# Staging of expert weights for experts 1, 2, 7 and 8: four half-slot buffers with per-half moves in place of two whole-slot buffers

A Trainium2 kernel in raw Bass, reviewed for correctness before it was run.

## The reference

~~~python
import jax, jax.numpy as jnp
from jax import lax
import numpy as np
D_MODEL = 1024
BATCH = 1
SEQ = 256
DEPTH = 1
HEAD_DIM = 64
DIL_GROUPS = ((128, 1), (512, 4), (2048, 16))
DIL_HEADS_PER_GROUP = 4
DIL_HEADS = DIL_HEADS_PER_GROUP * len(DIL_GROUPS)
DIL_OUT = DIL_HEADS_PER_GROUP * HEAD_DIM
SB_HEADS = 8
SB_OUT = SB_HEADS * HEAD_DIM
ROPE_THETA = 500000.0
ROPE_DIMS = HEAD_DIM // 4
Q_BLOCK = 128
N_EXPERTS = 32
TOP_K = 4
D_EXPERT = D_MODEL
SWIGLU_ALPHA = 1.702
SWIGLU_LIMIT = 7.0
MOE_BLOCK = 256
NORM_EPS = 1e-6
NEG_INF = -1e30
IN_COLS = 3 * DIL_HEADS * HEAD_DIM + 3 * SB_HEADS * HEAD_DIM + 2 * D_MODEL
kernel_name = "hybrid_dilated_stickbreaking_moe_layer"
def rms_norm(x, gain):
    xf = x.astype(jnp.float32)
    y = xf * lax.rsqrt(jnp.mean(xf * xf, axis=-1, keepdims=True) + NORM_EPS)
    return (y * gain.astype(jnp.float32)).astype(x.dtype)
def partial_rope(t, positions):
    half = ROPE_DIMS // 2
    inv_freq = ROPE_THETA ** (-(jnp.arange(half, dtype=jnp.float32) * 2.0 / ROPE_DIMS))
    ang = positions.astype(jnp.float32)[..., None] * inv_freq
    cos = jnp.cos(ang)[:, :, None, :]
    sin = jnp.sin(ang)[:, :, None, :]
    tr = t[..., :ROPE_DIMS].astype(jnp.float32)
    t1, t2 = tr[..., :half], tr[..., half:]
    rot = jnp.concatenate([t1 * cos - t2 * sin, t2 * cos + t1 * sin], axis=-1)
    return jnp.concatenate([rot.astype(t.dtype), t[..., ROPE_DIMS:]], axis=-1)
def dilated_group_attention(q, k, v, window, dilation):
    b, s, h, hd = q.shape
    r = dilation
    n_back = window // dilation
    length = s // r
    nb = -(-length // Q_BLOCK)
    lp = nb * Q_BLOCK
    def to_sub(t):
        t = t.reshape(b, length, r, h, hd).transpose(0, 2, 1, 3, 4)
        t = jnp.pad(t, ((0, 0), (0, 0), (0, lp - length), (0, 0), (0, 0)))
        return t.reshape(b, r, nb, Q_BLOCK, h, hd).astype(jnp.float32)
    def with_prev(t):
        prev = jnp.pad(t, ((0, 0), (0, 0), (1, 0), (0, 0), (0, 0), (0, 0)))[:, :, :-1]
        return jnp.concatenate([prev, t], axis=3)
    qs = to_sub(q)
    kc = with_prev(to_sub(k))
    vc = with_prev(to_sub(v))
    scores = jnp.einsum('brnqhd,brnkhd->brnhqk', qs, kc) * (hd ** -0.5)
    blk = jnp.arange(nb)[:, None, None]
    qi = jnp.arange(Q_BLOCK)[None, :, None] + Q_BLOCK
    ki = jnp.arange(2 * Q_BLOCK)[None, None, :]
    dist = qi - ki
    valid = (dist >= 0) & (dist <= n_back) & (blk * Q_BLOCK + ki - Q_BLOCK >= 0)
    scores = jnp.where(valid[None, None, :, None], scores, NEG_INF)
    m = jnp.max(scores, axis=-1, keepdims=True)
    p = jnp.exp(scores - m)
    den = jnp.sum(p, axis=-1)
    out = jnp.einsum('brnhqk,brnkhd->brnqhd', p, vc) / jnp.swapaxes(den, -1, -2)[..., None]
    lse = jnp.swapaxes(m[..., 0] + jnp.log(den), -1, -2)
    def from_sub(t):
        t = t.reshape((b, r, lp) + t.shape[4:])[:, :, :length]
        return jnp.swapaxes(t, 1, 2).reshape((b, s) + t.shape[3:])
    return from_sub(out), from_sub(lse)
def dilated_mixture(q, k, v):
    outs, lses = [], []
    for g, (window, dilation) in enumerate(DIL_GROUPS):
        sl = slice(g * DIL_HEADS_PER_GROUP, (g + 1) * DIL_HEADS_PER_GROUP)
        o, l = dilated_group_attention(q[:, :, sl], k[:, :, sl], v[:, :, sl], window, dilation)
        outs.append(o)
        lses.append(l)
    outs = jnp.stack(outs)
    alpha = jax.nn.softmax(jnp.stack(lses), axis=0)
    return jnp.sum(alpha[..., None] * outs, axis=0)
def stick_breaking_attention(q, k, v):
    b, s, h, hd = q.shape
    nb = s // Q_BLOCK
    qb = jnp.moveaxis(q.reshape(b, nb, Q_BLOCK, h, hd), 1, 0).astype(jnp.float32)
    kf = k.astype(jnp.float32)
    vf = v.astype(jnp.float32)
    key_idx = jnp.arange(s)
    def one_block(args):
        q_blk, i = args
        z = jnp.einsum('bqhd,bkhd->bhqk', q_blk, kf) * (hd ** -0.5)
        t = i * Q_BLOCK + jnp.arange(Q_BLOCK)
        causal = key_idx[None, :] < t[:, None]
        log_beta = jax.nn.log_sigmoid(z)
        log_not = jnp.where(causal, -jax.nn.softplus(z), 0.0)
        suffix = lax.cumsum(log_not, axis=3, reverse=True) - log_not
        weights = jnp.where(causal, jnp.exp(log_beta + suffix), 0.0)
        return jnp.einsum('bhqk,bkhd->bqhd', weights, vf)
    out = lax.map(one_block, (qb, jnp.arange(nb)))
    return jnp.moveaxis(out, 0, 1).reshape(b, s, h, hd)
def hybrid_mixer(h, positions, w_in, w_branch_a, w_branch_b, w_out):
    b, s, _ = h.shape
    widths = [DIL_HEADS * HEAD_DIM] * 3 + [SB_HEADS * HEAD_DIM] * 3 + [D_MODEL, D_MODEL]
    cuts = [int(v) for v in np.cumsum(widths)[:-1]]
    proj = h @ w_in
    qa, ka, va, qb, kb, vb, ga, gb = jnp.split(proj, cuts, axis=-1)
    qa = partial_rope(qa.reshape(b, s, DIL_HEADS, HEAD_DIM), positions)
    ka = partial_rope(ka.reshape(b, s, DIL_HEADS, HEAD_DIM), positions)
    va = va.reshape(b, s, DIL_HEADS, HEAD_DIM)
    ya = dilated_mixture(qa, ka, va).reshape(b, s, DIL_OUT).astype(h.dtype) @ w_branch_a
    yb = stick_breaking_attention(qb.reshape(b, s, SB_HEADS, HEAD_DIM),
                                  kb.reshape(b, s, SB_HEADS, HEAD_DIM),
                                  vb.reshape(b, s, SB_HEADS, HEAD_DIM)).reshape(b, s, SB_OUT).astype(h.dtype) @ w_branch_b
    merged = jax.nn.sigmoid(ga) * ya + jax.nn.sigmoid(gb) * yb
    return merged @ w_out
def clamped_swiglu(hu):
    x_glu = jnp.minimum(hu[..., ::2], SWIGLU_LIMIT)
    x_lin = jnp.clip(hu[..., 1::2], -SWIGLU_LIMIT, SWIGLU_LIMIT)
    return x_glu * jax.nn.sigmoid(SWIGLU_ALPHA * x_glu) * (x_lin + 1.0)
def moe_ffn(h, w_router, b_router, w_up, b_up, w_down, b_down):
    b, s, d = h.shape
    n_tok = b * s
    xf = h.reshape(n_tok, d)
    logits = (xf @ w_router + b_router).astype(jnp.float32)
    top_val, top_idx = lax.top_k(logits, TOP_K)
    top_w = jax.nn.softmax(top_val, axis=-1)
    n_assign = n_tok * TOP_K
    flat_e = top_idx.reshape(-1)
    flat_tok = jnp.arange(n_assign, dtype=jnp.int32) // TOP_K
    order = jnp.argsort(flat_e, stable=True)
    e_sorted = flat_e[order]
    counts = jnp.bincount(flat_e, length=N_EXPERTS)
    padded = (counts + MOE_BLOCK - 1) // MOE_BLOCK * MOE_BLOCK
    pad_end = jnp.cumsum(padded)
    pad_start = pad_end - padded
    start = jnp.cumsum(counts) - counts
    dest = pad_start[e_sorted] + jnp.arange(n_assign) - start[e_sorted]
    n_blocks = -(-n_assign // MOE_BLOCK) + N_EXPERTS
    n_slots = n_blocks * MOE_BLOCK
    tok_buf = jnp.full((n_slots,), n_tok, jnp.int32).at[dest].set(flat_tok[order])
    gate_buf = jnp.zeros((n_slots,), jnp.float32).at[dest].set(top_w.reshape(-1)[order])
    block_expert = jnp.minimum(jnp.searchsorted(pad_end, jnp.arange(n_blocks) * MOE_BLOCK, side='right'),
                               N_EXPERTS - 1)
    x_pad = jnp.concatenate([xf, jnp.zeros((1, d), xf.dtype)], axis=0)
    def expert_chunk(args):
        toks, e = args
        hu = x_pad[toks] @ w_up[e] + b_up[e]
        return clamped_swiglu(hu) @ w_down[e] + b_down[e]
    ys = lax.map(expert_chunk, (tok_buf.reshape(n_blocks, MOE_BLOCK), block_expert))
    ys = ys.reshape(n_slots, d).astype(jnp.float32) * gate_buf[:, None]
    out = jnp.zeros((n_tok + 1, d), jnp.float32).at[tok_buf].add(ys)[:n_tok]
    return out.reshape(b, s, d).astype(h.dtype)
def setup_inputs(seed: int = 0) -> dict:
    key = jax.random.key(seed)
    ks = jax.random.split(key, 24)
    def normal(k, shape, scale):
        return jax.random.normal(k, shape, jnp.float32) * scale
    L, D, E, F = DEPTH, D_MODEL, N_EXPERTS, D_EXPERT
    positions = (jnp.arange(SEQ, dtype=jnp.int32)[None, :]
                 + jax.random.randint(ks[2], (BATCH, 1), 0, 4096, dtype=jnp.int32))
    return {
        "x": normal(ks[0], (BATCH, SEQ, D), 1.0),
        "c": normal(ks[1], (BATCH, D), 1.0),
        "positions": positions,
        "ada_w": normal(ks[3], (L, D, 6 * D), D ** -0.5),
        "ada_b": normal(ks[4], (L, 6 * D), 0.01),
        "norm_mix_pre": 1.0 + normal(ks[5], (L, D), 0.05),
        "norm_mix_post": 1.0 + normal(ks[6], (L, D), 0.05),
        "norm_ffn_pre": 1.0 + normal(ks[7], (L, D), 0.05),
        "norm_ffn_post": 1.0 + normal(ks[8], (L, D), 0.05),
        "w_in": normal(ks[9], (L, D, IN_COLS), D ** -0.5),
        "w_branch_a": normal(ks[10], (L, DIL_OUT, D), DIL_OUT ** -0.5),
        "w_branch_b": normal(ks[11], (L, SB_OUT, D), SB_OUT ** -0.5),
        "w_out": normal(ks[12], (L, D, D), D ** -0.5),
        "w_router": normal(ks[13], (L, D, E), D ** -0.5),
        "b_router": normal(ks[14], (L, E), 0.01),
        "w_up": normal(ks[15], (L, E, D, 2 * F), D ** -0.5),
        "b_up": normal(ks[16], (L, E, 2 * F), 0.01),
        "w_down": normal(ks[17], (L, E, F, D), F ** -0.5),
        "b_down": normal(ks[18], (L, E, D), 0.01),
    }
def reference(x, c, positions, ada_w, ada_b, norm_mix_pre, norm_mix_post, norm_ffn_pre, norm_ffn_post,
              w_in, w_branch_a, w_branch_b, w_out, w_router, b_router, w_up, b_up, w_down, b_down):
    for layer in range(DEPTH):
        mod = (jax.nn.silu(c) @ ada_w[layer] + ada_b[layer]).astype(x.dtype)
        shift1, scale1, gate1, shift2, scale2, gate2 = jnp.split(mod[:, None, :], 6, axis=-1)
        h = rms_norm(x, norm_mix_pre[layer]) * (1.0 + scale1) + shift1
        y = hybrid_mixer(h, positions, w_in[layer], w_branch_a[layer], w_branch_b[layer], w_out[layer])
        x = (x + gate1 * rms_norm(y, norm_mix_post[layer])).astype(x.dtype)
        h = rms_norm(x, norm_ffn_pre[layer]) * (1.0 + scale2) + shift2
        y = moe_ffn(h, w_router[layer], b_router[layer], w_up[layer], b_up[layer], w_down[layer], b_down[layer])
        x = (x + gate2 * rms_norm(y, norm_ffn_post[layer])).astype(x.dtype)
    return x
_drawn_inputs = setup_inputs
def setup_inputs(seed=0):
    import zlib
    import numpy as np
    out = dict(_drawn_inputs(seed))
    spreads = {}
    factors = {'b_up': 8.0, 'b_down': 8.0}
    for name, (base, spread) in spreads.items():
        noise = np.random.default_rng([zlib.crc32(name.encode()), seed]).standard_normal(out[name].shape)
        drawn = base * np.exp(spread * noise) if base else spread * noise
        out[name] = __import__('jax').numpy.asarray(drawn.astype(out[name].dtype))
    for name, factor in factors.items():
        out[name] = (out[name] * factor).astype(out[name].dtype)
    return out
~~~

## The kernel before

This version passed the check below.

Parts that the change does not touch are left out, as marked.

~~~python
from contextlib import ExitStack
import numpy as np
import concourse.bass as bass
from concourse import mybir
ALU = mybir.AluOpType
ACT = mybir.ActivationFunctionType
F32 = mybir.dt.float32
I32 = mybir.dt.int32
AX_X = mybir.AxisListType.X
ds = bass.ds
P = 128
D = 1024
KT = D // P
T = 256
TT = T // P
HD = 64
NG, SLOTS = 3, 4
DIL_W = NG * SLOTS * HD
SB_H = 8
SB_W = SB_H * HD
QA, KA, VA = 0, DIL_W, 2 * DIL_W
QB = 3 * DIL_W
KB, VB = QB + SB_W, QB + 2 * SB_W
GA = QB + 3 * SB_W
GB = GA + D
HALF = 8
E = 32
TOPK = 4
F = 1024
FT = F // P
LIMIT, ALPHA = 7.0, 1.702
EPS = 1e-6
SCALE = HD ** -0.5
NEG = -1e30
CW = 512
DQ = D // 4
RING = 6
UP_BY_WAY = {1: 0, 2: 2, 7: 3, 8: 5}
DOWN_BY_WAY = {1: 1, 7: 4}
PASSES = [[(4, 0)], [(2, 0)], [(2, 0), (4, 64)], [(1, 0)],
          [(1, 0), (4, 128)], [(1, 0), (2, 128)], [(1, 0), (1, 128)]]
CLASS_FROM = [33, 65, 97, 129, 161, 193]
NC = len(PASSES)
QUARTERS = 4
BEHIND = (1, 2, 4, 3, 5, 6)
SPILLED = [0, 0, 0, 0, 1, 2, 4]
TURN_BANKS = [[6], [4], [4, 5], [4, 6], [4, 5, 6], [4, 5, 6], [4, 5, 6, 7]]
GATHER_BANKS = [(5, 7), (6, 7), (7, 6), (5, 7), (7, 3), (7, 3), (3, 2)]
FIRST_BANKS = (4, 5)
EXTRA_BANKS = [[], [], [], [], [4], [4], [4, 5]]
MAX_X = 2
DOWN_BANKS = [[[4]], [[5]], [[4], [5]], [[4, 6]], [[4, 5], [6]], [[4, 5], [6]], [[4, 5], [6, 7]]]
MAX_U, MAX_T, MAX_D = 8, 4, 4
TRI = 384
def up_units(k):
    out = []
    banks = [4, 5, 6, 7, 3, 2, 1, 0]
    for p, (G, _) in enumerate(PASSES[k]):
        each = 2 * F // G
        w = min(CW, each)
        for j in range(each // w):
            out.append((p, banks[len(out)], w, [g * each + j * CW for g in range(G)], j * CW // 2))
    return out
def down_tiles(k, p):
    each = KT // PASSES[k][p][0]
    return [(i % each, i // each) for i in range(FT)]
C_ID = 0
C_EPS = C_ID + P
C_SEL = C_EPS + 1
C_FREQ = C_SEL + 1
C_COLS = C_FREQ + HALF
R_ADAB, R_G = 0, 48
R_C = R_G + 4 * KT
R_N = R_C + KT
C_FIRST = C_COLS + R_N
C_ONE, C_LE, C_GE, C_ST, C_NG, C_IOTA = (C_FIRST + i * P for i in range(6))
C_MASK = C_IOTA + T
C_I32 = C_MASK + NG * P + NG * T
C_I64 = C_I32 + P
C_STACK = C_I64 + P
C_RANK = C_STACK + E
C_NUM = C_RANK + E
C_W = C_NUM + 1
LATE_W = CW + DQ + KT * E + E
# ... lines 85 to 120 left out
class Units:
# ... lines 122 to 128 left out
    def wait_free(self, eng, name):
        b, n = self.place[name]
        if not isinstance(n, int) or n > 0:
            eng.wait_ge(self.free[b], n)
    def wait_full(self, eng, name):
        b, n = self.place[name]
        eng.wait_ge(self.full[b], n + 1)
    def wait_read(self, eng, name):
        b, n = self.place[name]
        eng.wait_ge(self.free[b], n + 1)
def layer_kernel(nc, a, out):
    ctx = ExitStack()
    with ctx:
        def sb(name, width, dt=F32, rows=P):
            return ctx.enter_context(nc.sbuf_tensor(name, [rows, width], dt))
        def sem(name):
            return ctx.enter_context(nc.semaphore(name))
        ring = sb("ring", RING * KT * CW)
        cst = sb("cst", C_W)
        x_res = sb("x_res", TT * D)
        area = sb("area", TT * D + KT * T + 14848 + 2048)
        yaT = sb("yaT", 2 * T)
        grow = sb("grow", D)
        late = sb("late", LATE_W)
        mod = sb("mod", 48)
        small = sb("small", 96)
        rope = sb("rope", 6 * TT * HALF)
        pos_i = sb("pos_i", TT, I32)
        order_i = sb("order_i", 2 * (E + 1), I32)
        xn = area[:, 0:TT * D]
        hT = area[:, TT * D:TT * D + KT * T]
        arena = area[:, TT * D + KT * T:]
        ybT, silu_rep = arena[:, 10752:10752 + 4 * T], arena[:, 11776:11776 + KT * 32]
        extra = [area[:, TT * D:TT * D + KT * CW], arena[:, 8192:8192 + KT * CW]]
        cols = cst[:, C_COLS:C_COLS + R_N]
        bup, b_down_sb = late[:, 0:CW], late[:, CW:CW + DQ]
        w_router_sb, b_router_sb = late[:, CW + DQ:LATE_W - E], late[0:1, LATE_W - E:LATE_W]
        ident = cst[:, C_ID:C_ID + P]
        ones = cst[:, C_ONE:C_ONE + P]
        tri_le = cst[:, C_LE:C_LE + P]
        tri_ge = cst[:, C_GE:C_GE + P]
        iota = cst[:, C_IOTA:C_IOTA + T]
        def slot(g):
            s = g % RING
            return ring[:, s * KT * CW:(s + 1) * KT * CW]
        def chunk(g, width=CW, kt=KT):
            return slot(g)[:, 0:kt * width].rearrange("p (k n) -> p k n", k=kt)
        x3 = x_res[:, :].rearrange("p (t d) -> p t d", t=TT)
        kept = xn[:, :].rearrange("p (b n) -> p b n", n=CW)
        xn3 = xn[:, :].rearrange("p (t d) -> p t d", t=TT)
        hT3 = hT[:, :].rearrange("p (k t) -> p k t", k=KT)
        def region(at, shape):
            n = int(np.prod(shape))
            v = arena[:, at:at + n]
            if len(shape) == 2:
                v = v.rearrange("p (x y) -> p x y", x=shape[0])
            elif len(shape) == 3:
                v = v.rearrange("p (x y z) -> p x y z", x=shape[0], y=shape[1])
            return v
        qk = region(0, (TT, 2 * DIL_W))
        vtok = region(3072, (TT, DIL_W + SB_W))
        qkT = region(5632, (12, T))
        sbT = region(8704, (8, T))
        gates = region(12288, (16, T))
        sbw = region(12288, (10, TRI))
        prob = xn[:, 0:NG * P + NG * T]
        def sb_weight(h):
# ... lines 196 to 202 left out
        def dil_weight(i, g):
            if i % 2 == 0:
                return probT[:, g, :]
            return probT2[:, g, :] if g < 2 else xn[:, NG * TRI:NG * TRI + TRI]
        merged = region(5632, (KT, T))
        brw = region(7680, (4, T))
        XT = region(2048, (KT, T))
        hid = region(4096, (2, F))
        hidT = region(6144, (2, F))
        Y = hid
        S = region(16384, (TT, T))
        Sg = region(12288, (2, TT * P))
        GT = region(12800, (2, T))
# ... lines 216 to 228 left out
        gain2 = region(9216, (D,))
        junk = arena[:, 8192:8192 + D]
        last_junk = (junk, gain2)
        shift_rep = hT[:, 0:KT * P].rearrange("p (k t) -> p k t", k=KT)
        lbias = lg[:, 5, E:2 * E]
        psum = ctx.enter_context(nc.psum_tensor("psum", [P, 8 * 512], F32))
        ps = [psum[:, b * 512:(b + 1) * 512] for b in range(8)]
        acc4 = psum[:, 0:4 * 512].rearrange("p (c t n) -> p c t n", c=4, t=TT)
        bank_full = [sem(f"bank_full{b}") for b in range(8)]
        bank_free = [sem(f"bank_free{b}") for b in range(8)]
        slot_full = [sem(f"slot_full{s}") for s in range(RING)]
        ld_cst, ld_pos, ld_small = map(sem, ("ld_cst", "ld_pos", "ld_small"))
        ld_x = [sem(f"ld_x{tt}") for tt in range(TT)]
        xn_ready, ec_ready, silu_ready, ang_ready, rope_ready = map(sem, (
            "xn_ready", "ec_ready", "silu_ready", "ang_ready", "rope_ready"))
        rot_done, pick_ready, sb_na, sb_e, sb_ln = map(sem, (
            "rot_done", "pick_ready", "sb_na", "sb_e", "sb_ln"))
        sb_sp, sb_l, sb_w, dl_max, dl_exp = map(sem, (
            "sb_sp", "sb_l", "sb_w", "dl_max", "dl_exp"))
        dl_p, sig_ready, merged_ready, x1_ready = map(sem, (
            "dl_p", "sig_ready", "merged_ready", "x1_ready"))
        lmod_ready, sel_ready, lexp_ready, lmax_ready, gate_ready = map(sem, (
            "lmod_ready", "sel_ready", "lexp_ready", "lmax_ready", "gate_ready"))
        cls_ready, s_ready, g_ready, sg_ready = map(sem, (
            "cls_ready", "s_ready", "g_ready", "sg_ready"))
        place_ready, order_ready, first_slots = sem("place_ready"), sem("order_ready"), sem("first_slots")
        gates_wide = sem("gates_wide")
        m_ready, act_ready, acc_done, out_ready, stored = map(sem, (
            "m_ready", "act_ready", "acc_done", "out_ready", "stored"))
        rms_ready, sq_ready = map(sem, (
            "rms_ready", "sq_ready"))
        up_full, dn_full, dn_read, ht_full, ht_read, gt_full, gt_read, xg_full, xg_read = map(sem, (
            "up_full", "dn_full", "dn_read", "ht_full", "ht_read", "gt_full", "gt_read",
            "xg_full", "xg_read"))
        ada_sum, sum_zero, ld_bias = map(sem, ("ada_sum", "sum_zero", "ld_bias"))
        ld_gain = [sem("ld_gain1"), sem("ld_gain2")]
        up_pair = [sem(f"up_pair{i}") for i in range(KT // 2)]
        dn_half = [sem(f"dn_half{i}") for i in range(2)]
        up_used, dn_used = sem("up_used"), sem("dn_used")
        extra_full, extra_read = ([sem(f"{n}{j}") for j in range(2)] for n in ("extra_full", "extra_read"))
        xe_full, xe_read = sem("xe_full"), sem("xe_read")
        spilled, restored = sem("spilled"), sem("restored")
        chain = sem("chain")
        sbq_part = [sem(f"sbq_part{q}") for q in range(QUARTERS - 1)]
        weighed = sem("weighed")
        front = []
        where = {}
        def add_chunk(name, src, kt=KT, width=CW):
            where[name] = len(front)
            front.append((src.rearrange("p (k n) -> p k n", k=kt), kt, width))
        def add_ada(m):
            add_chunk(f"ada{m}", a["ada_w"][m - 4])
        def add_in(name, c0):
            add_chunk(name, a["w_in"][c0 // CW if c0 <= VA else 4 + (c0 - QB) // CW])
        add_chunk("adaq0", a["ada_quarters"][0])
        add_in("sbq", QB)
        for q in range(1, QUARTERS):
            add_chunk(f"adaq{q}", a["ada_quarters"][q])
        for name, c0 in (("sbk", KB), ("sbv", VB)):
            add_in(name, c0)
        for m in range(3):
            if m < 2:
                add_ada(4 + m)
            add_in(f"qk{m}", m * CW)
        add_in("va0", VA)
        add_chunk("va1", a["w_in_va1"], KT, DIL_W - CW)
        for m in range(4):
            add_in(f"gate{m}", GA + m * CW)
            add_ada(6 + m)
        add_chunk("wa", a["w_branch_a"], 2, D)
        add_chunk("wb", a["w_branch_b"], 4, D)
        add_chunk("wo0", a["w_out"][0])
        add_chunk("wo1", a["w_out"][1])
        for m in (10, 11):
            add_ada(m)
        NF = len(front)
        un = Units(bank_full, bank_free)
        for q in range(QUARTERS):
            un.add(f"hT{q}", 2 + q)
            un.add(f"ar{q}", 6)
            un.add(f"ada_a{q}", 7)
        for i, n in enumerate(("sbq0", "sbq1", "sbk0", "sbk1", "sbv0", "sbv1", "qk00", "qk01", "qk10", "qk11", "qk20",
                               "qk21", "va00", "va01", "va1")):
            un.add(n, i % 2 + (2 if n.startswith("sbk") else 0))
        un.add("g0", 0)
        for h in range(SB_H):
            un.add(f"z{h}", 2 + h % 2)
            un.add(f"c{h}", 4 + h % 2)
            if h % 2:
                un.add(f"sbo{h // 2}", 6 + h // 2 % 2)
        for u, b in enumerate((1, 0, 5, 6, 1, 0)):
            un.add(f"qkT{u}", b)
        for i in range(SLOTS):
# ... lines 322 to 361 left out
        def up_weights(kk):
            return slot(NF + kk // 2)[:, kk % 2 * 2 * F:(kk % 2 + 1) * 2 * F]
        def down_weights(kk):
            return slot(NF + 4 + kk // 4)[:, kk % 4 * D:(kk % 4 + 1) * D]
        def expert_at(eng, e):
            return eng.value_load(order_i[0:1, ds(e, 1)], min_val=0, max_val=E - 1)
        def class_at(eng, e):
            return eng.value_load(order_i[0:1, ds(E + 1 + e, 1)], min_val=0, max_val=NC - 1)
        def by_class(eng, cls, body, tag, root, again=None):
            only = [eng.engine]
            nc.br_cmp(cls, 0, f"{tag}_near", f"{tag}_rare1", "IS_EQ", engines=only)
            for k in range(1, NC):
                nc.switch_bb(f"{tag}_rare{k}", parent=root)
                if k < NC - 1:
                    nc.br_cmp(cls, k, f"{tag}_far{k}", f"{tag}_rare{k + 1}", "IS_EQ", engines=only)
                else:
                    nc.br(f"{tag}_far{k}", engines=only)
            with nc.body(f"{tag}_near", parent=root, valid_engines=only):
# ... lines 380 to 382 left out
            def others():
                for k in BEHIND:
                    with nc.body(f"{tag}_far{k}", parent=root, valid_engines=only):
                        body(k)
                        if again:
                            again(f"{tag}_over{k}")
                        else:
                            nc.br(f"{tag}_done", engines=only)
                    if again:
# ... lines 392 to 412 left out
        block = ctx.enter_context(nc.Block())
        @block.sync
        def _(sp):
            sp.dma_start(cst[:, 0:C_FIRST], a["cst"][:, 0:C_FIRST]).then_inc(ld_cst, 16)
            sp.dma_start(x3[:, 1, :], a["x"][0][P:T, :]).then_inc(ld_x[1], 16)
            def sbq_load(q):
                g = where["sbq"]
                done = sbq_part[q] if q < QUARTERS - 1 else slot_full[g % RING]
                ks = slice(2 * q, 2 * q + 2)
                sp.dma_start(chunk(g)[:, ks, :], front[g][0][:, ks, :]).then_inc(done, 16)
            for g, (src, kt, width) in enumerate(front):
                if names[g] == "sbq":
                    continue
                if g >= RING:
                    sp.wait_ge(*released[names[g - RING]])
                sp.dma_start(chunk(g, width, kt), src).then_inc(slot_full[g % RING], 16)
                for q in range(QUARTERS):
                    if names[g] == f"adaq{q}":
                        sbq_load(q)
            def up_load(e, j):
                src = a["w_up"][ds(e, 1), j, :, :]
                sp.dma_start(slot(NF + j), src.rearrange("e p n -> p (e n)")).then_inc(up_pair[j], 16)
            def down_load(e, j):
                src = a["w_down"][ds(e, 1), j, :, :]
                sp.dma_start(slot(NF + 4 + j), src.rearrange("e p n -> p (e n)")).then_inc(dn_half[j], 16)
            for j in range(KT // 2):
                sp.wait_ge(*released[names[NF + j - RING]])
                up_load(0, j)
            for j in range(2):
                sp.wait_ge(*released[names[NF + 4 + j - RING]])
                down_load(0, j)
            sp.wait_ge(order_ready, 1)
            un.wait_full(sp, "logit1")
            def up_by_way(number, e):
                for j in range(2):
                    if UP_BY_WAY[e]:
                        sp.wait_ge(extra_read[j], UP_BY_WAY[e])
                    sp.dma_start(extra[j], a["w_up"][ds(number, 1), j, :, :].rearrange("e p n -> p (e n)")
                                 ).then_inc(extra_full[j], 16)
            def up_rest(number, e):
                sp.wait_ge(up_used, (KT - 2) * e)
                up_load(number, 2)
                sp.wait_ge(up_full, MAX_U * e)
                up_load(number, 3)
            def down_by_way(number, e):
                for j in range(2):
                    sp.wait_ge(extra_read[j], DOWN_BY_WAY[e])
                    sp.dma_start(extra[j], a["w_down"][ds(number, 1), j, :, :].rearrange("e p n -> p (e n)")
                                 ).then_inc(extra_full[j], 16)
            def down_direct(number, e):
                sp.wait_ge(dn_used, (FT // 2 - 1) * e - (FT // 2 - 1) + 2)
                down_load(number, 0)
                sp.wait_ge(dn_full, MAX_D * e)
                down_load(number, 1)
            def direct(first, last):
                with sp.Fori(first, last) as e:
                    number = expert_at(sp, e)
                    for j in range(KT // 2):
                        if j < KT // 2 - 1:
                            sp.wait_ge(up_used, (KT - 2) * e - (KT - 2) + 2 * j + 2)
                        else:
                            sp.wait_ge(up_full, MAX_U * e)
                        up_load(number, j)
                    down_direct(number, e)
            def two_by_way(first):
                with sp.Fori(first, first + 1) as e:
                    number = expert_at(sp, e)
                    up_by_way(number, first)
                    down_by_way(number, first)
                    up_rest(number, first)
                with sp.Fori(first + 1, first + 2) as e:
                    number = expert_at(sp, e)
                    up_by_way(number, first + 1)
                    up_rest(number, first + 1)
                    down_direct(number, first + 1)
            two_by_way(1)
            direct(3, 7)
            two_by_way(7)
            direct(9, E)
            for tt in range(TT):
                sp.wait_ge(out_ready, 2 * (tt + 1))
                sp.dma_start(out[0, tt * P:(tt + 1) * P, :], xn3[:, tt, :]).then_inc(stored, 16)
            sp.wait_ge(stored, 16 * TT)
        @block.gpsimd
        def _(gp):
            def moved(j, to, landed):
                for c in range(KT):
                    ins = gp.tensor_copy(to[:, c * CW:(c + 1) * CW], extra[j][:, c * CW:(c + 1) * CW])
                ins.then_inc(landed, 16)
            for e in sorted(UP_BY_WAY):
                for j in range(2):
                    gp.wait_ge(extra_full[j], 16 * (UP_BY_WAY[e] + 1))
                    gp.wait_ge(up_used, (KT - 2) * (e - 1) + 2 * j + 2)
                    moved(j, slot(NF + j), up_pair[j])
                    gp.wait_ge(up_pair[j], 16 * e + 16)
                    gp.sem_inc(extra_read[j], 1)
                if e not in DOWN_BY_WAY:
                    continue
                for j in range(2):
                    gp.wait_ge(extra_full[j], 16 * (DOWN_BY_WAY[e] + 1))
                    if j == 0:
                        gp.wait_ge(dn_used, (FT // 2 - 1) * (e - 1) + 2)
                    else:
                        gp.wait_ge(dn_full, MAX_D * e)
                    moved(j, slot(NF + 4 + j), dn_half[j])
                    gp.wait_ge(dn_half[j], 16 * e + 16)
                    gp.sem_inc(extra_read[j], 1)
        @block.tensor
        def _(pe):
            def arrived(name):
                g = where[name]
                pe.wait_ge(slot_full[g % RING], 16 * (g // RING + 1))
                return g
            def fill(name, steps):
                un.wait_free(pe, name)
                for s in steps:
                    ins = pe.matmul(s[0], s[1], s[2], start=s[3], stop=s[4], skip_group_check=True)
                ins.then_inc(bank_full[un.bank(name)], 1)
            def turn(name, pairs):
                un.wait_free(pe, name)
                for o, i_, idn in pairs:
                    ins = pe.transpose(o, i_, idn)
                ins.then_inc(bank_full[un.bank(name)], 1)
            def bank(name):
                return ps[un.bank(name)]
            def tok_unit(name, w, tt, width=CW, col=0, last=True, first=True):
                o = bank(name)[:, col:col + width]
                return [(o, hT3[:, k, tt * P:(tt + 1) * P], w[:, k, 0:width], k == 0, k == KT - 1) for k in range(KT)]
            def chan_unit(name, w, m0):
                r = []
                for m in range(2):
                    c0 = (m0 + m) * P
                    r += [(bank(name)[:, m * T:(m + 1) * T], w[:, k, c0:c0 + P], hT3[:, k, :], k == 0, k == KT - 1)
                          for k in range(KT)]
                return r
            def ada_rows(q):
                w = chunk(arrived(f"adaq{q}"))
                fill(f"ar{q}", [(bank(f"ar{q}")[32 * (k % 4):32 * (k % 4) + 32, :], silu_rep[:, k * 32:(k + 1) * 32],
                                 w[:, k, :], k < 4, k >= 4) for k in range(KT)])
            def ada_columns(q):
# ... lines 553 to 583 left out
            for q in range(QUARTERS):
                if q < QUARTERS - 1:
                    ada_rows(q + 1)
                    pe.wait_ge(sbq_part[q], 16)
                else:
                    arrived("sbq")
                un.wait_read(pe, f"hT{q}")
# ... lines 591 to 604 left out
            def sb_scores(h):
# ... lines 606 to 609 left out
                for i in pair:
                    un.wait_free(pe, f"z{i}")
                for lo, to, c0 in ((0, slice(0, T), 0), (P, slice(T, TRI), P)):
                    for i in pair:
                        q, k = sb_head(i)
                        ins = pe.matmul(bank(f"z{i}")[:, to], k[:, lo:lo + P], q[:, c0:T], start=True, stop=True,
                                        skip_group_check=True)
                        if lo:
# ... lines 618 to 625 left out
            def sb_out(h):
                name = f"sbo{h // 2}"
                un.wait_free(pe, name)
                for tt, to, of in ((0, slice(0, T), slice(0, T)), (1, slice(P, T), slice(T, TRI))):
                    for i in (h, h + 1):
                        if tt == 0:
                            pe.wait_ge(sb_w, i + 1)
                        ins = pe.matmul(bank(name)[i % 2 * HD:i % 2 * HD + HD, to],
                                        vtok[:, tt, DIL_W + i * HD:DIL_W + (i + 1) * HD], sb_weight(i)[:, of],
                                        start=tt == 0, stop=tt == 1, skip_group_check=True)
# ... lines 636 to 659 left out
            def qk_turned(us):
                for u in us:
                    turn(f"qkT{u}", [(bank(f"qkT{u}")[:, i * T + tt * P:i * T + (tt + 1) * P],
                                      qk[:, tt, m * P:(m + 1) * P], ident)
                                     for i, m in enumerate(qk_blocks(u)) for tt in range(TT)])
            pe.wait_ge(rot_done, 1)
            qk_turned(range(6))
# ... lines 667 to 670 left out
            for i in range(SLOTS):
# ... lines 672 to 675 left out
                fill(f"s{i}0", [(ps[2][:, g * P:(g + 1) * P], q[:, 0:P], k[:, 0:P], True, True)
                                for g, (q, k) in enumerate(qk_h)])
                fill(f"s{i}1", [(ps[3][:, g * T:(g + 1) * T], q[:, P:T], k, True, True)
                                for g, (q, k) in enumerate(qk_h[0:2])])
                fill(f"s{i}2", [(ps[4][:, 0:T], qk_h[2][0][:, P:T], qk_h[2][1], True, True)])
                gate_unit(2 * i or 1)
# ... lines 682 to 690 left out
                if i % 2 == 0:
                    continue
                for j in (i - 1, i):
                    for g in range(NG):
# ... lines 695 to 697 left out
                for g in range(NG):
                    for tt, to, of in ((0, slice(0, T), slice(0, T)), (1, slice(P, T), slice(T, TRI))):
                        for j in (i - 1, i):
                            h = g * SLOTS + j
                            ins = pe.matmul(bank(name)[j % 2 * HD:j % 2 * HD + HD, to],
                                            vtok[:, tt, h * HD:(h + 1) * HD], dil_weight(j, g)[:, of],
                                            start=(g == 0 and tt == 0), stop=(g == NG - 1 and tt == 1),
# ... lines 705 to 813 left out
            def body(e, k):
# ... lines 815 to 818 left out
                turns = MAX_T * e + MAX_T - n_t
                for count, missing in ((up_full, MAX_U - n_u), (ht_full, MAX_T - n_t), (dn_full, MAX_D - n_d),
                                       (xe_full, MAX_X - len(EXTRA_BANKS[k]))):
                    if missing:
                        pe.sem_inc(count, missing)
                pe.wait_ge(xg_read, 2 * e + 2)
                pe.wait_ge(s_ready, e + 1)
# ... lines 826 to 833 left out
                def up_bias(u):
                    p, b, w, firsts, _ = units[u]
                    G, _ = passes[p]
# ... lines 837 to 840 left out
                    elif b in EXTRA_BANKS[k][:1]:
                        pe.wait_ge(xe_read, MAX_X * e + MAX_X)
                    for g, c0 in enumerate(firsts):
                        pe.matmul(ps[b][g * P // G:(g + 1) * P // G, 0:w], pick[:, c0 // CW, 0:P // G],
                                  bup[:, c0 % CW:c0 % CW + w], start=True, stop=False, skip_group_check=True)
                def up_step(u, kk):
                    p, b, w, firsts, _ = units[u]
                    G, t0 = passes[p]
                    wt = up_weights(kk)
                    for g, c0 in enumerate(firsts):
                        ins = pe.matmul(ps[b][g * P // G:(g + 1) * P // G, 0:w], XT[:, kk, t0:t0 + P // G],
                                        wt[:, c0:c0 + w], start=False, stop=kk == KT - 1, skip_group_check=True)
                    return ins
                for u in sorted(range(n_u), key=lambda u: (units[u][1] < 4, units[u][1] in EXTRA_BANKS[k])):
                    up_bias(u)
                last = KT if n_u == 1 else KT - 2
                for kk in range(last):
                    if kk % 2 == 0:
                        pe.wait_ge(up_pair[kk // 2], 16 * e + 16)
                    for u in range(n_u) if kk % 2 == 0 else reversed(range(n_u)):
                        ins = up_step(u, kk)
                    if kk == KT - 1:
                        ins.then_inc(up_full, 1)
                    elif kk < KT - 2:
                        ins.then_inc(up_used, 1)
                if last < KT:
                    pe.wait_ge(up_pair[KT // 2 - 1], 16 * e + 16)
                    for u in range(n_u):
                        for kk in range(last, KT):
                            ins = up_step(u, kk)
                        ins.then_inc(up_full, 1)
                def turn_four(i):
                    at = 0
                    for p, (G, _) in enumerate(passes):
                        blocks = KT // G
                        for c in range(-(-blocks // 4)):
# ... lines 877 to 897 left out
                elif k == 3:
# ... lines 899 to 901 left out
                    gathers(GATHER_BANKS[k], 1)
                else:
                    for i in range(n_t):
                        turn_four(i)
# ... lines 906 to 910 left out
                for kk in range(FT):
                    if kk % 4 == 0:
                        pe.wait_ge(dn_half[kk // 4], 16 * e + 16)
                    for p in range(len(passes)) if kk % 2 else reversed(range(len(passes))):
                        G, _ = passes[p]
                        M, W = P // G, D // G
                        q, of = down_tiles(k, p)[kk]
                        for d, b in enumerate(DOWN_BANKS[k][p]):
                            w = min(W, CW)
                            for g in range(G):
                                ins = pe.matmul(ps[b][g * M:(g + 1) * M, 0:w],
                                                hidT[:, p, q * P + of * M:q * P + (of + 1) * M],
                                                down_weights(kk)[:, g * W + d * CW:g * W + d * CW + w],
                                                start=kk == 0, stop=kk == FT - 1, skip_group_check=True)
                            if kk == FT - 1:
                                ins.then_inc(dn_full, 1)
                    if kk % 2 and kk < FT - 1:
                        ins.then_inc(dn_used, 1)
                pe.wait_ge(dn_read, MAX_D * e + MAX_D)
                if two:
                    pe.wait_ge(restored, e + 1)
                for p, (G, _) in reversed(list(enumerate(passes))):
                    for q in range(4 // G):
                        for tt in range(TT):
# ... lines 935 to 943 left out
        def _(act):
# ... lines 945 to 954 left out
            act.activation(small[:, 18:20], small[:, 18:20], ACT.Sqrt, scale=1.0 / D,
                           bias=cst[:, C_EPS:C_EPS + 1]).then_inc(rms_ready, 1)
            act.sem_inc(rms_ready, 1)
            act.activation(small[:, 8:16], cols[:, R_C:R_C + KT], ACT.Exp, scale=-1.0).then_inc(ec_ready, 1)
            act.wait_ge(ang_ready, 1)
            act.activation(rope[:, 4 * 16:6 * 16], rope[:, 2 * 16:4 * 16], ACT.Sin).then_inc(rope_ready, 1)
            def copy_out(name, dst, src=None):
                un.wait_full(act, name)
                b = ps[un.bank(name)]
                ins = act.activation(dst, b[:, :] if src is None else src, ACT.Copy)
                ins.then_inc(bank_free[un.bank(name)], 1)
            def two(ap):
# ... lines 967 to 993 left out
            for h in range(SB_H + 2):
                if h < len(dil):
                    n, tt, c = dil[h]
                    dst = qk[:, tt, c * CW:(c + 1) * CW] if c < 3 else vtok[:, tt, 0:CW]
                    copy_out(n, dst)
                elif h == len(dil):
# ... lines 1000 to 1064 left out
            ins.then_inc(gates_wide, 1)
            def modulated(k, to, of):
                return act.activation(XT[:, k, to], of, ACT.Identity, scale=small[:, 72 + k:73 + k],
                                      bias=mod[:, 24 + k:25 + k])
            def extra_out(k, i):
# ... lines 1070 to 1082 left out
            def body(e, k):
                passes, units = PASSES[k], up_units(k)
                n_u = len(units)
                act.wait_ge(gt_full, e + 1)
                act.sem_inc(sg_ready, MAX_U - n_u) if n_u < MAX_U else None
                if len(EXTRA_BANKS[k]) < MAX_X:
                    act.sem_inc(xe_read, MAX_X - len(EXTRA_BANKS[k]))
                if not SPILLED[k]:
                    act.sem_inc(spilled, 1)
                act.activation(GT[:, 0:len(passes), :],
                               ps[7][:, 0:len(passes) * T].rearrange("p (c t) -> p c t", t=T), ACT.Copy).then_inc(gt_read, 1)
# ... lines 1094 to 1096 left out
                if SPILLED[k]:
# ... lines 1098 to 1100 left out
                    ins.then_inc(spilled, 1)
                for u, (_, _, w, _, _) in enumerate(units):
                    act.wait_ge(g_ready, MAX_U * e + MAX_U - n_u + u + 1)
                    act.activation(xw[:, 4 + u % 2, 0:w // 2], xw[:, u % 2, 0:w // 2], ACT.Sigmoid,
# ... lines 1105 to 1134 left out
        def _(v):
# ... lines 1136 to 1151 left out
            link(ins)
            v.sem_inc(xn_ready, 1)
            v.wait_ge(ec_ready, 1)
            link(v.tensor_scalar(small[:, 8:16], small[:, 8:16], 1.0, None, ALU.add))
# ... lines 1156 to 1169 left out
            magic = 1.5 * 2.0 ** 23
            for q, (quarter, add) in enumerate(((0.0, 0.0), (0.25, float(np.pi / 2)))):
                to = arg[:, q * n:(q + 1) * n]
                link(v.tensor_scalar(turns, ang, float(1 / (2 * np.pi)), quarter, ALU.mult, ALU.add))
                link(v.tensor_scalar(turns, turns, magic, None, ALU.add))
                link(v.tensor_scalar(turns, turns, magic, None, ALU.subtract))
                link(v.scalar_tensor_tensor(out=to, in0=turns, scalar=-c1, in1=ang, op0=ALU.mult, op1=ALU.add))
                link(v.scalar_tensor_tensor(out=to, in0=turns, scalar=-c2, in1=to, op0=ALU.mult, op1=ALU.add))
                link(v.scalar_tensor_tensor(out=to, in0=turns, scalar=-c3, in1=to, op0=ALU.mult, op1=ALU.add))
                link(v.tensor_scalar(to, to, add, 3.1415925, ALU.add, ALU.min))
                link(v.tensor_scalar(to, to, -3.1415925, None, ALU.max))
            v.sem_inc(ang_ready, 1)
            def mod_part(unit, m0, m1):
                un.wait_full(v, unit)
# ... lines 1184 to 1205 left out
            def blocks(ap):
                return ap[:, 0:P], ap[:, T:TRI]
            def sum_step(m, k, first):
                g = where[f"ada{m}"]
                w, to = chunk(g), ada_sums[m - 4]
                if k == 0:
                    v.wait_ge(slot_full[g % RING], 16 * (g // RING + 1))
                if k == 0 and first:
                    link(v.tensor_scalar(to, w[:, k, :], small[:, k:k + 1], None, ALU.mult))
                else:
                    link(v.scalar_tensor_tensor(out=to, in0=w[:, k, :], scalar=small[:, k:k + 1], in1=to,
# ... lines 1217 to 1239 left out
            def sb_third(h):
                un.wait_full(v, f"c{h}")
                L = sbw[:, 8 + h % 2, :]
# ... lines 1243 to 1479 left out
            def body(e, k):
# ... lines 1481 to 1527 left out
                for p, (G, _) in enumerate(passes):
                    w = min(D // G, CW)
                    for d, b in enumerate(DOWN_BANKS[k][p]):
                        v.wait_ge(dn_full, MAX_D * e + MAX_D - n_d + at + 1)
                        v.tensor_copy(Y[:, p, d * w:(d + 1) * w], ps[b][:, 0:w]).then_inc(dn_read, 1)
                        at += 1
# ... lines 1534 to 1566 left out
_OUT = (1, T, D)
# ... lines 1568 to 1605 left out
def kernel(**inputs):
# ... lines 1607 to 1610 left out
    for name, value in laid_out(inputs).items():
        v = np.ascontiguousarray(value)
        arrays[f"in_{name}"] = v
        a[name] = nc.dram_tensor(f"in_{name}", v.shape, mybir.dt.from_np(v.dtype), kind="ExternalInput").ap()
    out = nc.dram_tensor("out_0", _OUT, F32, kind="ExternalOutput").ap()
# ... lines 1616 to 1619 left out
~~~

## The change

The kernel prefetches some expert weights into idle SBUF and lets GpSimd copy them into the weight ring once the matmuls have released it. This version splits the two whole-slot staging buffers into four half-slot buffers, each with its own `extra_full` and `extra_read` semaphore. A half can then be loaded, moved and reused as soon as its own k-steps are done. The freed buffers also stage the first half of the down weights for experts 2 and 8, which were loaded directly before.

~~~diff
--- before.py
+++ after.py
@@ -34,10 +34,11 @@
 NEG = -1e30
 CW = 512
 DQ = D // 4
 RING = 6
-UP_BY_WAY = {1: 0, 2: 2, 7: 3, 8: 5}
-DOWN_BY_WAY = {1: 1, 7: 4}
+UP_BY_WAY = {1: (0, 0, 0, 0), 2: (2, 2, 2, 2), 7: (4, 4, 3, 3), 8: (6, 6, 5, 5)}
+DOWN_BY_WAY = {1: (1, 1, 1, 1), 2: (3, 3), 7: (5, 5, 4, 4), 8: (7, 7)}
+HALF_SLOT = KT * CW // 2
 PASSES = [[(4, 0)], [(2, 0)], [(2, 0), (4, 64)], [(1, 0)],
           [(1, 0), (4, 128)], [(1, 0), (2, 128)], [(1, 0), (1, 128)]]
 CLASS_FROM = [33, 65, 97, 129, 161, 193]
 NC = len(PASSES)
@@ -158,9 +159,10 @@
         xn = area[:, 0:TT * D]
         hT = area[:, TT * D:TT * D + KT * T]
         arena = area[:, TT * D + KT * T:]
         ybT, silu_rep = arena[:, 10752:10752 + 4 * T], arena[:, 11776:11776 + KT * 32]
-        extra = [area[:, TT * D:TT * D + KT * CW], arena[:, 8192:8192 + KT * CW]]
+        extra = [area[:, TT * D:TT * D + HALF_SLOT], area[:, TT * D + HALF_SLOT:TT * D + 2 * HALF_SLOT],
+                 arena[:, 8192:8192 + HALF_SLOT], arena[:, 8192 + HALF_SLOT:8192 + 2 * HALF_SLOT]]
         cols = cst[:, C_COLS:C_COLS + R_N]
         bup, b_down_sb = late[:, 0:CW], late[:, CW:CW + DQ]
         w_router_sb, b_router_sb = late[:, CW + DQ:LATE_W - E], late[0:1, LATE_W - E:LATE_W]
         ident = cst[:, C_ID:C_ID + P]
@@ -264,9 +266,9 @@
         ld_gain = [sem("ld_gain1"), sem("ld_gain2")]
         up_pair = [sem(f"up_pair{i}") for i in range(KT // 2)]
         dn_half = [sem(f"dn_half{i}") for i in range(2)]
         up_used, dn_used = sem("up_used"), sem("dn_used")
-        extra_full, extra_read = ([sem(f"{n}{j}") for j in range(2)] for n in ("extra_full", "extra_read"))
+        extra_full, extra_read = ([sem(f"{n}{j}") for j in range(4)] for n in ("extra_full", "extra_read"))
         xe_full, xe_read = sem("xe_full"), sem("xe_read")
         spilled, restored = sem("spilled"), sem("restored")
         chain = sem("chain")
         sbq_part = [sem(f"sbq_part{q}") for q in range(QUARTERS - 1)]
@@ -442,29 +444,31 @@
                 sp.wait_ge(*released[names[NF + 4 + j - RING]])
                 down_load(0, j)
             sp.wait_ge(order_ready, 1)
             un.wait_full(sp, "logit1")
+            def by_way(src, h, use):
+                x = h % 4
+                if use:
+                    sp.wait_ge(extra_read[x], use)
+                sp.dma_start(extra[x], src[:, h % 2 * HALF_SLOT:(h % 2 + 1) * HALF_SLOT]).then_inc(extra_full[x], 16)
             def up_by_way(number, e):
-                for j in range(2):
-                    if UP_BY_WAY[e]:
-                        sp.wait_ge(extra_read[j], UP_BY_WAY[e])
-                    sp.dma_start(extra[j], a["w_up"][ds(number, 1), j, :, :].rearrange("e p n -> p (e n)")
-                                 ).then_inc(extra_full[j], 16)
+                for h, use in enumerate(UP_BY_WAY[e]):
+                    by_way(a["w_up"][ds(number, 1), h // 2, :, :].rearrange("e p n -> p (e n)"), h, use)
             def up_rest(number, e):
                 sp.wait_ge(up_used, (KT - 2) * e)
                 up_load(number, 2)
                 sp.wait_ge(up_full, MAX_U * e)
                 up_load(number, 3)
             def down_by_way(number, e):
-                for j in range(2):
-                    sp.wait_ge(extra_read[j], DOWN_BY_WAY[e])
-                    sp.dma_start(extra[j], a["w_down"][ds(number, 1), j, :, :].rearrange("e p n -> p (e n)")
-                                 ).then_inc(extra_full[j], 16)
-            def down_direct(number, e):
-                sp.wait_ge(dn_used, (FT // 2 - 1) * e - (FT // 2 - 1) + 2)
-                down_load(number, 0)
-                sp.wait_ge(dn_full, MAX_D * e)
-                down_load(number, 1)
+                for h, use in enumerate(DOWN_BY_WAY[e]):
+                    by_way(a["w_down"][ds(number, 1), h // 2, :, :].rearrange("e p n -> p (e n)"), h, use)
+            def down_direct(number, e, halves=(0, 1)):
+                for j in halves:
+                    if j == 0:
+                        sp.wait_ge(dn_used, (FT // 2 - 1) * e - (FT // 2 - 1) + 2)
+                    else:
+                        sp.wait_ge(dn_full, MAX_D * e)
+                    down_load(number, j)
             def direct(first, last):
                 with sp.Fori(first, last) as e:
                     number = expert_at(sp, e)
                     for j in range(KT // 2):
@@ -482,10 +486,11 @@
                     up_rest(number, first)
                 with sp.Fori(first + 1, first + 2) as e:
                     number = expert_at(sp, e)
                     up_by_way(number, first + 1)
+                    down_by_way(number, first + 1)
                     up_rest(number, first + 1)
-                    down_direct(number, first + 1)
+                    down_direct(number, first + 1, (1,))
             two_by_way(1)
             direct(3, 7)
             two_by_way(7)
             direct(9, E)
@@ -494,30 +499,29 @@
                 sp.dma_start(out[0, tt * P:(tt + 1) * P, :], xn3[:, tt, :]).then_inc(stored, 16)
             sp.wait_ge(stored, 16 * TT)
         @block.gpsimd
         def _(gp):
-            def moved(j, to, landed):
-                for c in range(KT):
-                    ins = gp.tensor_copy(to[:, c * CW:(c + 1) * CW], extra[j][:, c * CW:(c + 1) * CW])
-                ins.then_inc(landed, 16)
+            def half_moved(h, use, to):
+                gp.wait_ge(extra_full[h], 16 * (use + 1))
+                for c in range(KT // 2):
+                    ins = gp.tensor_copy(to[:, h % 2 * HALF_SLOT + c * CW:h % 2 * HALF_SLOT + (c + 1) * CW],
+                                         extra[h][:, c * CW:(c + 1) * CW])
+                ins.then_inc(extra_read[h], 1)
+                gp.wait_ge(extra_read[h], use + 1)
             for e in sorted(UP_BY_WAY):
-                for j in range(2):
-                    gp.wait_ge(extra_full[j], 16 * (UP_BY_WAY[e] + 1))
-                    gp.wait_ge(up_used, (KT - 2) * (e - 1) + 2 * j + 2)
-                    moved(j, slot(NF + j), up_pair[j])
-                    gp.wait_ge(up_pair[j], 16 * e + 16)
-                    gp.sem_inc(extra_read[j], 1)
-                if e not in DOWN_BY_WAY:
-                    continue
-                for j in range(2):
-                    gp.wait_ge(extra_full[j], 16 * (DOWN_BY_WAY[e] + 1))
-                    if j == 0:
-                        gp.wait_ge(dn_used, (FT // 2 - 1) * (e - 1) + 2)
+                for h, use in enumerate(UP_BY_WAY[e]):
+                    gp.wait_ge(up_used, (KT - 2) * (e - 1) + h + 1)
+                    half_moved(h, use, slot(NF + h // 2))
+                    if h % 2:
+                        gp.sem_inc(up_pair[h // 2], 16)
+                for h, use in enumerate(DOWN_BY_WAY[e]):
+                    if h < 3:
+                        gp.wait_ge(dn_used, (FT // 2 - 1) * (e - 1) + h + 1)
                     else:
                         gp.wait_ge(dn_full, MAX_D * e)
-                    moved(j, slot(NF + 4 + j), dn_half[j])
-                    gp.wait_ge(dn_half[j], 16 * e + 16)
-                    gp.sem_inc(extra_read[j], 1)
+                    half_moved(h, use, slot(NF + 4 + h // 2))
+                    if h % 2:
+                        gp.sem_inc(dn_half[h // 2], 16)
         @block.tensor
         def _(pe):
             def arrived(name):
                 g = where[name]
~~~

## The check

The check is the build for the chip, then a run in the instruction-level simulator with its race detector on. The run must end, and the outputs must be finite and agree with the reference within bounds. The ways it can end:

A. it passes
B. a data race: two accesses to the same memory (SBUF, PSUM or DRAM) that nothing orders, a PSUM bank conflict among them
C. a semaphore race: a wait that different increments can meet, or an increment or clear that is not ordered with a wait and can change what the wait sees
D. deadlock or hang: instructions wait on each other for ever, whether the build finds the cycle, the simulator stops, or the run times out
E. NaN or inf turns up in an output or on the way
F. wrong values: finite, but they differ from the reference by more than the check allows
G. a read of memory that was never written or still holds another tile's data, or an access out of bounds
H. the build refuses the kernel: no space, an operand or instruction that the hardware rules do not allow, or a check of the builder such as low-precision accumulation
I. the chip stops the program with an error

## The review, before the run

**Buffers.** The four `extra` views tile exactly the two old ranges: hT, arena 0–2048, arena 8192–10240 and arena 10240–12288. Nothing outside the old footprint is touched. The first loads still follow `order_ready` and `logit1`, with no wait for use 0, as before.

**Use numbers.** Buffers 0 and 1 serve e1 up, e1 down, e2 up, e2 down, e7 up, e7 down, e8 up and e8 down, which is uses 0 to 7. Buffers 2 and 3 skip the e2 and e8 down loads, so e7 is 3 and 4 and e8 up is 5. The tuples state exactly that. SP waits `extra_read[x] >= use` before refilling and GpSimd waits `16 * (use + 1)`, so one DMA per buffer is in flight.

**Half against k-step, up.** `HALF_SLOT` is 2048, which is 2F, so half h of the up slots is `up_weights(h)`. PE raises `up_used` after kk 0 to 5, six per expert in either branch of `last`. The wait `(KT - 2) * (e - 1) + h + 1` is therefore the end of kk = h of expert e-1.

**Half against k-step, down.** Half h holds kk 2h and 2h+1. `dn_used` rises after kk 1, 3 and 5, so `3 * (e - 1) + h + 1` is right for h < 3. The last half uses `dn_full >= MAX_D * e`. Waiting on half of a slot is safe because the other half is neither written nor signalled.

**Publishing.** The last copy raises `extra_read[h]`, GpSimd waits for that value, and `sem_inc(up_pair[h // 2], 16)` follows the second half. Both halves have landed before PE's `16 * e + 16` can be met. A plain increment without that wait would be unsafe, but the wait is there. Earlier copies are covered by the last copy's completion on the same engine, as in the old `moved`.

**Shared counters.** `up_pair` and `dn_half` take 16 per expert from either SP's DMA or GpSimd, never both. For e2 and e8, `down_direct(..., (1,))` leaves out half 0, which GpSimd supplies, so `dn_half[0]` reaches 48 at e = 2. Each next increment comes after a PE counter that PE raised past its previous wait. `extra_read` has one producer; its next rise needs a DMA that SP issues after its own wait.

**Deadlock.**
- At e1, SP needs `extra_read >= 1`, which needs only expert 0's kk 0 to 3.
- At e2, the up refill of buffer 3 needs `dn_full >= 4`, expert 0 finished, whose weights are all loaded directly.
- The e2 down refill needs `extra_read[0]` and `[1]` at 3, so expert 1's kk 0 and 1, whose `up_pair[0]` GpSimd has already raised. Expert 1's pairs 2 and 3 were issued in e1's `up_rest`.
- SP issues all four up halves before the two down halves, the order in which GpSimd consumes them.
- e7 and e8 repeat this, with expert 6 fully issued by `direct(3, 7)`.

No cycle was found.

**Reuse at the tail.** `junk` and `gain2` lie in `extra[2]`, last read for e8 up. That read precedes `up_pair[1]` for e8, hence all later PE work. The new e8 down use touches only buffers 0 and 1 and is ordered through `dn_half[0]`.

**Shapes and numerics.** Four copies of 512 cover 2048 at `h % 2 * HALF_SLOT`. Copies are fp32 to fp32, and the arithmetic is unchanged. Four more semaphores bring the visible count to about 105, against the 256 on the core, of which some are reserved.

**Least trust.** Two places cannot be fully closed from the visible lines. One is slicing a register-indexed DRAM pattern after `rearrange` in `by_way`, together with more dynamic DMAs per SP loop body. The other is hidden Scalar code that loads `gain2`: if it waited on `extra_read[1]`, that index now names another buffer. A load with no such wait is the likelier form.

Chances: A 86%, B 4%, C 2%, D 2%, E 0.5%, F 1.5%, G 1%, H 2.5%, I 0.5%.

Forecast: A

## The result

The version passed the check. It also gave the right result on a Trainium2 chip.

## An earlier try

An earlier version of this change deadlocked:

~~~text
DeadlockException: Deadlock detected!
simulate(): machine quiescent with 49 timeline(s) still parked — deadlock:
  core 0 I-1734: parked on DeviceAcquire { device: Engine { engine: PE, component: WAIT_STAGE }, role: OTHER, parts: DeviceParts { mask: 65535, mode: 0 } }
  core 0 I-1734: parked on SemWait { wait: SyncWait { sync_type: semaphore, id: 181, ant_name: Some("up_pair1"), wait_mode: sem_ge_reg, wait_value: None, wait_reg: Some("PE_tmp_1722") }, receive_overhead_ns: 29 }
  core 0 I-1735: parked on DeviceAcquire { device: Engine { engine: PE, component: WAIT_STAGE }, role: OTHER, parts: DeviceParts { mask: 65535, mode: 0 } }
  core 0 I-1736: parked on DeviceAcquire { device: Engine { engine: PE, component: WAIT_STAGE }, role: OTHER, parts: DeviceParts { mask: 65535, mode: 0 } }
  core 0 I-1737: parked on DeviceAcquire { device: Engine { engine: PE, component: WAIT_STAGE }, role: OTHER, parts: DeviceParts { mask: 65535, mode: 0 } }
  core 0 I-1738: parked on DeviceAcquire { device: Engine { engine: PE, component: WAIT_STAGE }, role: OTHER, parts: DeviceParts { mask: 65535, mode: 0 } }
[cut]
~~~

From that version to this one:

~~~diff
--- before.py
+++ after.py
@@ -29,20 +29,20 @@
 F = 1024
 FT = F // P
 LIMIT, ALPHA = 7.0, 1.702
 EPS = 1e-6
 SCALE = HD ** -0.5
 NEG = -1e30
 CW = 512
 DQ = D // 4
 RING = 6
-UP_BY_WAY = {1: 0, 2: 2, 7: 4, 8: 6}
-DOWN_BY_WAY = {1: (1, 2), 2: (3, 1), 7: (5, 2), 8: (7, 1)}
+UP_BY_WAY = {1: (0, 0, 0, 0), 2: (2, 2, 2, 2), 7: (4, 4, 3, 3), 8: (6, 6, 5, 5)}
+DOWN_BY_WAY = {1: (1, 1, 1, 1), 2: (3, 3), 7: (5, 5, 4, 4), 8: (7, 7)}
 HALF_SLOT = KT * CW // 2
 PASSES = [[(4, 0)], [(2, 0)], [(2, 0), (4, 64)], [(1, 0)],
           [(1, 0), (4, 128)], [(1, 0), (2, 128)], [(1, 0), (1, 128)]]
 CLASS_FROM = [33, 65, 97, 129, 161, 193]
 NC = len(PASSES)
 QUARTERS = 4
 BEHIND = (1, 2, 4, 3, 5, 6)
 SPILLED = [0, 0, 0, 0, 1, 2, 4]
 TURN_BANKS = [[6], [4], [4, 5], [4, 6], [4, 5, 6], [4, 5, 6], [4, 5, 6, 7]]
@@ -445,28 +445,27 @@
                 down_load(0, j)
             sp.wait_ge(order_ready, 1)
             un.wait_full(sp, "logit1")
             def by_way(src, h, use):
                 x = h % 4
                 if use:
                     sp.wait_ge(extra_read[x], use)
                 sp.dma_start(extra[x], src[:, h % 2 * HALF_SLOT:(h % 2 + 1) * HALF_SLOT]).then_inc(extra_full[x], 16)
             def up_by_way(number, e):
-                for h in range(4):
-                    by_way(a["w_up"][ds(number, 1), h // 2, :, :].rearrange("e p n -> p (e n)"), h, UP_BY_WAY[e])
+                for h, use in enumerate(UP_BY_WAY[e]):
+                    by_way(a["w_up"][ds(number, 1), h // 2, :, :].rearrange("e p n -> p (e n)"), h, use)
             def up_rest(number, e):
                 sp.wait_ge(up_used, (KT - 2) * e)
                 up_load(number, 2)
                 sp.wait_ge(up_full, MAX_U * e)
                 up_load(number, 3)
             def down_by_way(number, e):
-                use, halves = DOWN_BY_WAY[e]
-                for h in range(2 * halves):
+                for h, use in enumerate(DOWN_BY_WAY[e]):
                     by_way(a["w_down"][ds(number, 1), h // 2, :, :].rearrange("e p n -> p (e n)"), h, use)
             def down_direct(number, e, halves=(0, 1)):
                 for j in halves:
                     if j == 0:
                         sp.wait_ge(dn_used, (FT // 2 - 1) * e - (FT // 2 - 1) + 2)
                     else:
                         sp.wait_ge(dn_full, MAX_D * e)
                     down_load(number, j)
             def direct(first, last):
@@ -503,25 +502,24 @@
         def _(gp):
             def half_moved(h, use, to):
                 gp.wait_ge(extra_full[h], 16 * (use + 1))
                 for c in range(KT // 2):
                     ins = gp.tensor_copy(to[:, h % 2 * HALF_SLOT + c * CW:h % 2 * HALF_SLOT + (c + 1) * CW],
                                          extra[h][:, c * CW:(c + 1) * CW])
                 ins.then_inc(extra_read[h], 1)
                 gp.wait_ge(extra_read[h], use + 1)
             for e in sorted(UP_BY_WAY):
-                for h in range(4):
+                for h, use in enumerate(UP_BY_WAY[e]):
                     gp.wait_ge(up_used, (KT - 2) * (e - 1) + h + 1)
-                    half_moved(h, UP_BY_WAY[e], slot(NF + h // 2))
+                    half_moved(h, use, slot(NF + h // 2))
                     if h % 2:
                         gp.sem_inc(up_pair[h // 2], 16)
-                use, halves = DOWN_BY_WAY[e]
-                for h in range(2 * halves):
+                for h, use in enumerate(DOWN_BY_WAY[e]):
                     if h < 3:
                         gp.wait_ge(dn_used, (FT // 2 - 1) * (e - 1) + h + 1)
                     else:
                         gp.wait_ge(dn_full, MAX_D * e)
                     half_moved(h, use, slot(NF + 4 + h // 2))
                     if h % 2:
                         gp.sem_inc(dn_half[h // 2], 16)
         @block.tensor
         def _(pe):
~~~

## Why

The earlier try decides the riskiest point. It used the same four half buffers, loads and moves. The printed difference between the two versions is the form of the use numbers: one per load for all buffers there, one per half here.

**Why the try hung.** It had `UP_BY_WAY = {1: 0, 2: 2, 7: 4, 8: 6}`. Buffers 0 and 1 are used four times by the end of expert 2: e1 up, e1 down, e2 up, e2 down. Buffers 2 and 3 miss the e2 down load, which stages only halves 0 and 1, so they are used three times.

At expert 7 the code order is as follows.
- SP, at h = 2: first `sp.wait_ge(extra_read[x], use)`, then the DMA that raises `extra_full[2]`.
- GpSimd, at h = 2, after publishing `up_pair[0]` and after its `up_used` wait, which expert 6 meets: first `gp.wait_ge(extra_full[h], 16 * (use + 1))`, then the copies, whose last raises `extra_read[2]`.
- PE: kk 0 and 1, then the wait for `up_pair[1]`.

SP waits for 4 with the count at 3. In the printed code only GpSimd raises that count, and it waits for 80 with `extra_full[2]` at 48. SP and GpSimd hold each other, and PE waits behind GpSimd for 128 with `up_pair[1]` at 112. The tool text shows PE parked on `up_pair1`. The SP and GpSimd waits, and the trip, come from counting, because the log is cut and the wait value sits in a register.

**Why this version does not.** `7: (4, 4, 3, 3)`, `7: (5, 5, 4, 4)` and `8: (6, 6, 5, 5)` give each buffer its own count. Both engines take `use` from the same tuples, so SP's refill wait and GpSimd's `16 * (use + 1)` name the same use.

**Overwriting ring weights.** Half h of an up slot pair is `up_weights(h)`, since `HALF_SLOT` is 2048 = 2F. PE raises `up_used` for kk 0 to 5, so `(KT - 2) * (e - 1) + h + 1` is met when step h of the previous expert ends. A down half holds two k-steps and `dn_used` rises after kk 1, 3 and 5, so the same h + 1 fits h below 3. The last half has no `dn_used` step, and `dn_full` at `MAX_D * e` covers it. Dropping the + 1 would let a copy write weights still being read (not run).

**Publishing.** `gp.wait_ge(extra_read[h], use + 1)` stands between the last copy and `gp.sem_inc(up_pair[h // 2], 16)`. The Trainium skill's PSUM page says that an increment on a sequencer-only instruction can fire before earlier engine work completes. Without the wait, PE could read a half that had not landed (not run).

**One supplier per half.** `down_direct(number, first + 1, (1,))` leaves out half 0 for experts 2 and 8. Keeping both halves would add a second 16 to `dn_half[0]`, so PE's next wait could pass early, and two writers would fill one slot (not run).

**Order on SP.** In the second trip all four up halves precede the two down halves, as GpSimd consumes them. `up_rest` for expert 2 then waits on expert 1, whose pairs 2 and 3 SP issued in the trip before.

**Not settled.** No run left out one of these waits alone. Which expert classes the drawn inputs reached is not shown, nor is whether the finer staging is faster. The loading of `gain2`, which lies in `extra[2]`, is not printed; the pass is the evidence that it is ordered.

## On a chip

The chip run gave the right result, so for that run the output is not in doubt. The Trainium skill's GPSIMD page describes eight GpSimd cores that run apart from each other; each copy here keeps its data on its own partitions. Other inputs, with other expert classes, are not shown.

## The review in hindsight

The forecast was right. The deciding step was counting uses buffer by buffer: "Buffers 2 and 3 skip the e2 and e8 down loads, so e7 is 3 and 4 and e8 up is 5." That is exactly the count on which the earlier try hung, and the review checked it against the tuples instead of taking them as given.

The deadlock walk held as well. It followed SP's refill waits in SP's own order and found, for each one it listed, an increment that earlier work supplies. It covered experts 1 and 2 with numbers and carried 7 and 8 over as a repeat; the counts for 7 and 8 had already been done under use numbers, so nothing was lost.

The two places named as least certain, the slice of a register-indexed pattern after `rearrange` and the hidden load of `gain2`, were closed by the build and the run. One line was thin: "Earlier copies are covered by the last copy's completion on the same engine, as in the old `moved`" leans on the old code. The firmer ground is that each GpSimd core takes its instructions in order and that completion needs all eight cores. The conclusion was sound.

## What to carry to other kernels

When a staging buffer is split, count the uses of each part separately. A load that fills only some of the parts makes their counts drift apart, and one shared use number then either asks the less used part for an increment that never comes, possibly several trips later, or lets the more used part be refilled too early. Write the list of uses per buffer over all trips and compare it with the wait on the producer and the wait on the consumer. When a sequencer increment publishes copied data, look before it for a wait that covers the last copy's completion, or an explicit drain of that engine.
